# A change to a kernel

A Trainium2 kernel in Tile. Each change is traced through the code before it is run; then its result is given, and at the end why.

## The inputs

From the reference program:

~~~python
D_MODEL = 1024
BATCH = 1
SEQ = 1024
DEPTH = 1
CHUNK = 64
BAND_CHUNKS = 9
ATTN_HEADS = 8
HEAD_DIM = 64
ATTN_WIDTH = ATTN_HEADS * HEAD_DIM
POOL_WINDOWS = (2, 4, 8, 16)
POOL_GROUPS = len(POOL_WINDOWS)
POOL_WIDTH = D_MODEL // 2
POOL_GROUP_DIM = POOL_WIDTH // POOL_GROUPS
MAX_REL_DIST = 256
N_REL = 2 * MAX_REL_DIST + 1
D_FF = 2816
CONV_WIDTH = 3
N_BRANCH = 2
IN_WIDTH = 3 * ATTN_WIDTH + POOL_WIDTH + N_BRANCH * D_MODEL
EPS = 1e-6
kernel_name = "hybrid_chunk_attn_pool_sandwich"
_drawn_inputs = setup_inputs
def setup_inputs(seed: int = 0) -> dict:
    key = jax.random.key(seed)
    ks = jax.random.split(key, 20)
    f32 = jnp.float32
    def nrm(k, shape, s):
        return jax.random.normal(k, shape, f32) * s
    return {
        "x": jax.random.normal(ks[0], (BATCH, SEQ, D_MODEL), f32),
        "norm_mix_pre": 1.0 + nrm(ks[1], (DEPTH, D_MODEL), 0.05),
        "w_in": nrm(ks[2], (DEPTH, D_MODEL, IN_WIDTH), D_MODEL ** -0.5),
        "b_gate": nrm(ks[3], (DEPTH, N_BRANCH * D_MODEL), 0.01),
        "rel_bias": nrm(ks[4], (DEPTH, ATTN_HEADS, N_REL), 0.1),
        "w_attn_out": nrm(ks[5], (DEPTH, ATTN_WIDTH, D_MODEL), ATTN_WIDTH ** -0.5),
        "w_pool_group": nrm(ks[6], (DEPTH, POOL_GROUPS, POOL_GROUP_DIM, POOL_GROUP_DIM), POOL_GROUP_DIM ** -0.5),
        "pool_scale": 1.0 + nrm(ks[7], (DEPTH, POOL_WIDTH), 0.1),
        "w_pool_out": nrm(ks[8], (DEPTH, POOL_WIDTH, D_MODEL), POOL_WIDTH ** -0.5),
        "w_o": nrm(ks[9], (DEPTH, D_MODEL, D_MODEL), D_MODEL ** -0.5),
        "norm_mix_post": 1.0 + nrm(ks[10], (DEPTH, D_MODEL), 0.05),
        "norm_ffn_pre": 1.0 + nrm(ks[11], (DEPTH, D_MODEL), 0.05),
        "w_up": nrm(ks[12], (DEPTH, D_MODEL, 2 * D_FF), D_MODEL ** -0.5),
        "conv_w": nrm(ks[13], (DEPTH, CONV_WIDTH, 2 * D_FF), CONV_WIDTH ** -0.5),
        "conv_b": nrm(ks[14], (DEPTH, 2 * D_FF), 0.01),
        "w_down": nrm(ks[15], (DEPTH, D_FF, D_MODEL), D_FF ** -0.5),
        "norm_ffn_post": 1.0 + nrm(ks[16], (DEPTH, D_MODEL), 0.05),
    }
def setup_inputs(seed=0):
    import zlib
    import numpy as np
    out = dict(_drawn_inputs(seed))
    spreads = {}
    factors = {'b_gate': 8.0, 'rel_bias': 6.42, 'conv_b': 7.049}
    for name, (base, spread) in spreads.items():
        noise = np.random.default_rng([zlib.crc32(name.encode()), seed]).standard_normal(out[name].shape)
        drawn = base * np.exp(spread * noise) if base else spread * noise
        out[name] = __import__('jax').numpy.asarray(drawn.astype(out[name].dtype))
    for name, factor in factors.items():
        out[name] = (out[name] * factor).astype(out[name].dtype)
    return out
~~~

## The kernel

This version passes the check below. Parts that the changes do not touch are left out, as marked.

~~~python
from contextlib import ExitStack, nullcontext
import numpy as np
import concourse.bass as bass
import concourse.tile as tile
from concourse import mybir
from concourse._compat import with_exitstack
from concourse.masks import make_identity
F32 = mybir.dt.float32
F32R = mybir.dt.float32r
AF = mybir.ActivationFunctionType
ALU = mybir.AluOpType
PSUM = bass.MemoryType.PSUM
DRAM = bass.MemoryType.DRAM
P = 128
S = 1024
D = 1024
H = 8
DH = 64
# ... lines 19 to 22 left out
C_BGATE = 0
C_PSCALE = 16
C_CB = 20
# ... lines 26 to 28 left out
IN_PAIRS = (
# ... lines 30 to 36 left out
def trunk(ctx, tc, xn, xt, w_first, w_in, cols, gain_pre, bias, w_ao, w_pg, w_po, w_o, gains, w_up, w_dn, out):
    nc = tc.nc
    A, V, G = nc.scalar, nc.vector, nc.gpsimd
    def pool(st, name, bufs, **kw):
        if kw.get("space") is not DRAM:
            kw["reuse_waits"] = "tile"
        return st.enter_context(tc.tile_pool(name=name, bufs=bufs, **kw))
    const = pool(ctx, "const", 1)
    rawp = pool(ctx, "rawp", 6)
    wsp = pool(ctx, "wsp", 4)
    dram = ctx.enter_context(tc.tile_pool(name="dram", bufs=1, space=DRAM))
    q_d = dram.tile([4, 2, P, S], F32, name="q_d")
    k_d = dram.tile([4, 2, P, S], F32, name="k_d")
    v_d = dram.tile([4, 2, P, 1024], F32, name="v_d")
    u_d = dram.tile([4, P, S], F32, name="u_d")
    sig_d = dram.tile([16, P, S], F32, name="sig_d")
# ... lines 53 to 58 stand in the diff
    def raw_tile(name):
        return rawp.tile([P, 2048], F32, tag="raw", name=name)
    def split(hi, lo, src, eng=None):
        r = A.copy(hi, src)
        (eng or V).tensor_tensor(lo, src, hi.bitcast(F32), ALU.subtract)
        return r
    def mm3(ps, wh, wl, xh, xl, start, stop):
        n = len(wh)
        for i in range(n):
            for p, (a, b) in enumerate(((wh, xh), (wh, xl), (wl, xh))):
                nc.tensor.matmul(
                    ps, a[i], b[i],
                    start=start and i == 0 and p == 0,
                    stop=stop and i == n - 1 and p == 2,
                    skip_group_check=True,
                )
    casts = []
    def split_w(src, name, eng=None, place=None):
        if place is not None:
            wt = place()
            wh, wl = wt[:, 0], wt[:, 1]
        else:
            wh = wsp.tile([P, 4, P], F32R, tag="wh", name=f"wh_{name}")
            wl = wsp.tile([P, 4, P], F32R, tag="wl", name=f"wl_{name}")
        casts.append(split(wh, wl, src, eng))
        return wh, wl
    def half_product(raw, X, psp, name, t, tag, evict, ns=1, ws=None, place=None, eng=None):
        w = raw.rearrange("p (f q k c) -> p f q k c", f=2, q=2, k=4)
        acc = [psp.tile([P, 512], F32, tag=tag, name=f"{name}_{f}{t}") for f in range(2)]
        ws = {} if ws is None else ws
        for n in range(ns):
            c = slice(n * 512 // ns, (n + 1) * 512 // ns)
            for i in range(2):
                for f in range(2):
                    if (f, i) not in ws:
                        ws[f, i] = split_w(w[:, f, i], f"{name}_{t}{i}{f}", eng, place)
                    wh, wl = ws[f, i]
                    th, tl = X[i, t]
# ... lines 97 to 100 left out
    def operands(tp, q, X=None):
        X = X or {}
        T = {f"B{i + 1}{j + 1}": x for (i, j), x in X.items()}
        def sp(name, src, tag=None, cols=False):
            tag = tag or name
            hi = tp.tile([P, 4, 512], F32R, tag=f"{tag}h", name=f"{name}h")
# ... lines 107 to 113 left out
        def sub(o, a, b, eng):
            for c in range(2):
                s = slice(2 * c, 2 * c + 2)
                eng.tensor_tensor(o[:, s], a[:, s], b[:, s], ALU.subtract)
# ... lines 118 to 131 left out
    class Pair:
        def __init__(self, raw, T, psp, tmp, name, evict, np_=6, eng=G):
            self.early, self.seed, self.eng, self.split, self.tags = False, False, eng, {}, "mm"
            self.weights(raw)
            self.T, self.psp, self.tmp, self.name, self.evict, self.np_ = T, psp, tmp, name, evict, np_
        def weights(self, raw):
            if raw is None:
                return
            w = raw.rearrange("p (f q k c) -> p f q k c", f=2, q=2, k=4)
            self.w11, self.w12, self.w21, self.w22 = w[:, 0, 0], w[:, 0, 1], w[:, 1, 0], w[:, 1, 1]
        def st(self, n):
            return self.tmp.tile([P, 4, P], F32, tag="S", name=f"{n}_{self.name}", bufs=4)
        def pt(self, n):
            return self.tmp.tile([P, 512], F32, tag="pp", name=f"{n}_{self.name}", bufs=self.np_)
        def bank(self, n):
            return self.psp.tile([P, 512], F32, tag=n, name=f"{n}_{self.name}")
        def prep(self, n, wsrc):
            self.split[n] = split_w(wsrc, f"{n}_{self.name}")
        def prod(self, ps, wsrc, tn, start, n):
            if n not in self.split:
                self.prep(n, wsrc)
            wh, wl = self.split.pop(n)
            th, tl = self.T[tn]
            mm3(ps, [wh[:, i] for i in range(4)], [wl[:, i] for i in range(4)],
                [th[:, i] for i in range(4)], [tl[:, i] for i in range(4)], start, True)
        def first(self):
            self.s1 = self.st("s1")
            self.eng.tensor_tensor(self.s1, self.w21, self.w22, ALU.add)
        def sums(self):
            self.s2, self.s4, self.s3 = self.st("s2"), self.st("s4"), self.st("s3")
            self.eng.tensor_tensor(self.s2, self.s1, self.w11, ALU.subtract)
            self.eng.tensor_tensor(self.s4, self.w12, self.s2, ALU.subtract)
            self.eng.tensor_tensor(self.s3, self.w11, self.w21, ALU.subtract)
        def p5(self):
            self.Y = self.bank("Y")
            self.c5 = self.pt("p5")
            self.prod(self.Y, self.s1, "T1", True, "5")
            if self.early and not self.seed:
                V.tensor_tensor(self.c5, self.Y, self.c1, ALU.add)
            else:
# ... lines 172 to 177 stand in the diff
            if self.early:
                self.X = self.bank(self.tags[0])
            else:
                self.X = self.bank("X")
                self.c1 = self.pt("p1")
            self.prod(self.X, self.w11, "B11", True, "1")
            A.copy(self.c1, self.X)
        def p2(self):
            Z = self.bank(self.tags[1] if self.early else "Z")
            self.prod(Z, self.w12, "B21", True, "2")
            self.evict(0, 0, Z, self.c1)
        def p6(self):
            self.u2 = self.pt("u2")
            if self.early:
                self.X = self.bank("X")
            if self.seed:
                A.copy(self.X, self.c1)
            self.prod(self.X, self.s2, "T2", self.early and not self.seed, "6")
            if self.early and not self.seed:
                V.tensor_tensor(self.u2, self.X, self.c1, ALU.add)
            else:
                A.copy(self.u2, self.X)
        def p3(self):
            self.prod(self.Y, self.s4, "B22", False, "3")
            self.evict(0, 1, self.Y, self.u2)
        def p7(self, last):
            self.prod(self.X, self.s3, "T3", False, "7")
            if last:
                self.c7 = self.pt("p7")
                A.copy(self.c7, self.X)
            self.evict(1, 1, self.X, self.c5)
        def p4(self, last):
            X, c = (self.bank("Z"), self.c7) if last else (self.X, self.c1 if self.early and not self.seed else None)
            self.prod(X, self.w22, "T4", last, "4")
            self.evict(1, 0, X, c)
    def run_pair(pair, after, hooks=(), begun=False):
# ... lines 214 to 235 left out
    def rstd_of(r, ssq, tmp, n, off=eps):
# ... lines 237 to 240 left out
        root = A.activation(s, ssq, AF.Sqrt, scale=1.0 / D, bias=off)
        V.reciprocal(r, s)
        if n == 1:
            V.scalar_tensor_tensor(a, r, r, v, ALU.mult, ALU.mult)
        else:
            V.tensor_tensor(a, r, r, ALU.mult)
            V.tensor_tensor(a, a, v, ALU.mult)
        V.tensor_scalar(a, a, -0.5, 1.5, ALU.mult, ALU.add)
        V.tensor_tensor(r, r, a, ALU.mult)
        return root
    def transpose_to(q, src, t, ps_tile, ev="AA"):
        js = slice((t % 4) * P, (t % 4) * P + P)
        for i in range(2):
            ps = ps_tile()
            for b in range(4):
                c = (4 * i + b) * P
# ... lines 257 to 263 stand in the diff
        psp = pool(ph, "ps1", 2, space=PSUM)
        raws = {}
        def load_win(pi):
            raws[pi] = raw_tile(f"win{pi}")
            nc.sync.dma_start(raws[pi], w_in[pi])
# ... lines 269 to 287 stand in the diff
        for tag in "mYXZ":
# ... lines 289 to 331 stand in the diff
        def scales(j):
            s = slice(4 * j, 4 * j + 4)
            for t in range(4 * j, 4 * j + 4):
                A.activation(sq, xts[t], AF.Square, accum_out=ssq[:, t:t + 1])
            return rstd_of(rst[:, s], ssq[:, s], tmp, 4)
# ... lines 337 to 360 stand in the diff
                s = slice(2 * c, 2 * c + 2)
                split(hi[:, s], lo[:, s], src[:, s])
        def sub(o, a, b):
            for c in range(2):
                s = slice(2 * c, 2 * c + 2)
                V.tensor_tensor(o[:, s], a[:, s], b[:, s], ALU.subtract)
        def store_split(dst, src, eng, scale=None):
            d = tmp.tile([P, 2, 512], F32R, tag="o", bufs=4, name="hl")
            hi, lo = d[:, 0], d[:, 1]
            if scale is None:
                split(hi, lo, src)
            else:
# ... lines 373 to 418 stand in the diff
            return u
        def pooled_path(m, u):
            w = POOL_WINDOWS[m]
            src = u
            step = 1
            while step < w:
                dst = tmp.tile([P, S], F32, tag="o", bufs=4, name=f"pl{m}_{step}")
                V.tensor_copy(dst[:, :step], src[:, :step])
                V.tensor_tensor(dst[:, step:], src[:, step:], src[:, :S - step], ALU.add)
                src = dst
                step *= 2
            e = w - 1
            V.tensor_tensor(src[:, :e], src[:, :e], cv[:, C_INV:C_INV + e], ALU.mult)
            V.tensor_tensor(src[:, :e], src[:, :e], u[:, :e], ALU.subtract)
            V.scalar_tensor_tensor(src[:, e:], src[:, e:], 1.0 / w, u[:, e:], ALU.mult, ALU.subtract)
# ... lines 434 to 440 stand in the diff
            wgh = out_tile(f"wgh{m}", F32R)[:, :P]
            wgl = out_tile(f"wgl{m}", F32R)[:, :P]
            split(wgh, wgl, wg)
            for j in range(2):
                s = slice(512 * j, 512 * j + 512)
                ps = psp.tile([P, 512], F32, tag="m", name=f"mxp{m}")
                mm3(ps, [wgh], [wgl], [hi[:, s]], [lo[:, s]], True, True)
# ... lines 448 to 599 stand in the diff
    atl = ap_.tile([P, 4, S], F32R, name="atl")
    wrp = pool(atp, "wrp", 2, side="right")
    def load_block(wsrc, m, name):
        wr = wrp.tile([P, 4, P], F32, tag="wr", name=f"wr_{name}{m}")
        nc.sync.dma_start(wr, wsrc[m])
        return wr
    def out_block(wr, m, xh, xl, ps_tile, name, eng=None):
        wh, wl = split_w(wr, f"{name}{m}", eng)
        r = []
        for j in range(2):
            s = slice(512 * j, 512 * j + 512)
            ps = ps_tile(s)
            mm3(ps, [wh[:, i] for i in range(4)], [wl[:, i] for i in range(4)],
                [xh[:, i, s] for i in range(4)], [xl[:, i, s] for i in range(4)], True, True)
            r.append((s, ps))
        return r
    yas = {}
    def load_ya(m):
        st = wrp.tile([P, 2, S], F32, tag="ya", name=f"ya{m}", bufs=3)
        nc.sync.dma_start(st[:, 0], sig_d[m])
        nc.sync.dma_start(st[:, 1], tb_d[m])
        yas[m] = st[:, 0], st[:, 1], load_block(w_ao, m, "ya")
    with ExitStack() as ph:
        atn = pool(ph, "attn", 2)
# ... lines 624 to 648 stand in the diff
        def load_yb(m):
            if 2 < m < 8:
                load_wy(m)
            sg = atn.tile([P, S], F32, tag="sg", name=f"sgb{m}")
            nc.sync.dma_start(sg, sig_d[8 + m])
            ybs[m] = sg
        def scores(h, J):
            qs, kh, kl, bt = heads[h]
# ... lines 657 to 717 left out
        def values_of(h, J):
# ... lines 719 to 725 left out
            for s in slots:
                kb = 2 * J - 4 + s
# ... lines 728 to 740 left out
        def yb_units():
            for m in range(8):
                sg = ybs[m]
                wh, wl = first_yb[m] if m < 2 else split_w(wys[m], f"yb{m}", V)
                for j in range(2):
                    s = slice(512 * j, 512 * j + 512)
                    ps = psf.tile([P, 512], F32, tag="f" if m == 0 and j else "yb", name="ybp")
                    for i in (0, 2):
                        mm3(ps, [wh[:, k] for k in (i, i + 1)], [wl[:, k] for k in (i, i + 1)],
                            [mx[0][i // 2][:, k, s] for k in range(2)],
                            [mx[1][i // 2][:, k, s] for k in range(2)],
                            i == 0, i == 2)
                        if i == 2:
                            V.tensor_tensor(sg[:, s], ps, sg[:, s], ALU.mult)
                            if j:
                                nc.sync.dma_start(tb_d[m], sg)
                                if m < 6:
# ... lines 758 to 768 stand in the diff
        for i in range(2):
            pth = atn.tile([P, 6, 256], F32R, name=f"pth{i}", bufs=1)
            ptl = atn.tile([P, 6, 256], F32R, name=f"ptl{i}", bufs=1)
            for t in (pth, ptl):
                G.memset(t[:, 0, 128:256].bitcast(F32), 0.0)
                G.memset(t[:, 5, 0:128].bitcast(F32), 0.0)
            PT.append((pth, ptl))
        units = yb_units()
        NU = [2, 2, 0, 1, 0, 1, 1, 2] + [0, 1, 1, 2] * 5 + [0, 1, 1, 1, 1, 1]
        steps = [(h, J) for h in range(H) for J in range(4)]
        for i in range(len(steps) + 2):
            if 0 < i < len(steps):
                h, J = steps[i]
                if J == 0 and 0 < h < 7:
                    load_head(h + 1)
# ... lines 784 to 787 left out
            if i == 1:
                with tc.issue_after(last["pst"].ins):
                    for _ in range(NU[i]):
# ... lines 791 to 793 left out
            if i == 0:
                with tc.issue_after(last["pst"].ins):
                    for _ in range(NU[i]):
                        next(units)
            elif i > 1:
                for _ in range(NU[i]):
                    next(units, None)
            if i >= 2:
                values_of(*steps[i - 2])
        load_ya(0)
# ... lines 804 to 809 stand in the diff
    mp = pool(mixp, "mixp", 1)
    mix = [[[(mp if j else home).tile([P, 4, 512], F32R, tag=f"m{i + 1}{x}", name=f"mix{j}{i}{x}")
             for i in range(2)] for x in "hl"] for j in range(2)]
    wopa = pool(mixp, "wopa", 4)
    wo = []
    def load_wo(k2):
        raw = raw_tile(f"wo{k2}")
        nc.sync.dma_start(raw.rearrange("p (k n) -> p k n", k=2),
                          w_o[2 * k2:2 * k2 + 2].rearrange("k p n -> p k n"))
        return raw
    def split_wo(raw, wop, eng=None):
        for k in range(2):
            hi = wop.tile([P, D], F32R, tag="woh", name="woh")
            lo = wop.tile([P, D], F32R, tag="wol", name="wol")
            split(hi, lo, raw[:, k * D:(k + 1) * D], eng)
            wo.append((hi, lo))
    with ExitStack() as ph:
        psy = pool(ph, "psy", 2, space=PSUM)
        wraw = []
        for m in range(8):
# ... lines 830 to 833 left out
            sg, tb, wr = yas[m]
# ... lines 835 to 849 left out
    raws = {}
    def load_wup(g):
        raws[g] = raw_tile(f"wup{g}")
# ... lines 853 to 857 left out
    with ExitStack() as ph:
        tmp = pool(ph, "tmp4", 2, side="right")
# ... lines 860 to 867 left out
            xts[t] = tmp.tile([P, D], F32, tag="xt", name=f"xt{t}", bufs=3)
# ... lines 869 to 883 left out
        def turn(t):
            transpose_to(q, xts[t], t, lambda: pst4.tile([P, 512], F32, tag="tp4", name="tp4"))
        X = {}
        def first(i):
            hi = home.tile([P, 4, 512], F32R, tag=f"m{i + 1}h", name=f"B{i + 1}1h")
            lo = home.tile([P, 4, 512], F32R, tag=f"m{i + 1}l", name=f"B{i + 1}1l")
            for c in range(4):
                split(hi[:, c], lo[:, c], q[i, 0][:, c])
            X[i, 0] = (hi, lo)
# ... lines 893 to 926 left out
    KH = NG // 2
    CH = (range(0, 4), range(4, 8), range(8, KH))
    blk = {}
    def load_chunk(name, c, place=None):
        i, j = int(name[1]) - 1, int(name[2]) - 1
        ks = CH[c]
# ... lines 933 to 944 left out
        hi, lo = split_w(src.rearrange("p (k c) -> p k c", k=4), n)
        return hi.rearrange("p k c -> p (k c)"), lo.rearrange("p k c -> p (k c)")
    with ExitStack() as ph:
        tmp = pool(ph, "tmp5", 2)
        Tp = pool(ph, "Tp5", 1)
        psp = pool(ph, "ps5", 2, space=PSUM)
# ... lines 951 to 954 left out
            def evict(f, t, ps, add):
                if g not in hus:
                    new_hu(g)
                d = hus[g][f][:, 512 * t:512 + 512 * t]
                with tc.high_priority() if (f, t) == (1, 1) else nullcontext():
                    if add is None:
                        A.copy(d, ps)
                    else:
                        added[f, t] = V.tensor_tensor(d, ps, add, ALU.add)
# ... lines 964 to 966 left out
        def operand(name, src):
            hi, lo = Tu[name] = [Tp.tile([P, 4, 512], F32R, tag=name + x, name=name + x) for x in "hl"]
            for c in range(2):
                s = slice(2 * c, 2 * c + 2)
                split(hi[:, s], lo[:, s], src[:, s])
        def sub(o, a, b):
            for c in range(2):
                s = slice(2 * c, 2 * c + 2)
                V.tensor_tensor(o[:, s], a[:, s], b[:, s], ALU.subtract)
        def ahead(g):
            p = Pair(None, Tu, psu, tmp, f"u{g}", None, 4)
            w = Tp.tile([P, 1024], F32, tag=("T3h", "T3l", "T4h")[g - 2], name=f"w12_{g}")
            nc.sync.dma_start(w, w_up[g][:, :1024])
            p.begin(w, p.pt("p1"))
            def evict(f, t, ps, add):
                d = p.pt("p2")
                V.tensor_tensor(d, ps, add, ALU.add)
                nc.sync.dma_start(e_d[0, g - 2], d)
            def first():
                p.p1()
                nc.sync.dma_start(e_d[1, g - 2], p.c1)
            def prep(n):
                with tc.high_priority():
                    p.prep(n, p.w11 if n == "1" else p.w12)
# ... lines 991 to 1013 left out
        for at, g in enumerate(seq):
# ... lines 1015 to 1121 left out
    with ExitStack() as ph:
# ... lines 1123 to 1125 left out
        def place(shape, dt, tag, name=None):
# ... lines 1127 to 1136 left out
        p1 = dn.tile([P, 4, 512], F32, name="p1")
        p7 = dn.tile([P, 4, 512], F32, name="p7")
        X = [psd.tile([P, 512], F32, name=f"X{t}") for t in range(4)]
        Y = [psd.tile([P, 512], F32, name=f"Y{t}") for t in range(4)]
# ... lines 1141 to 1149 left out
        def prod(ps, a, b, n, start, sums=(), ks=range(KH)):
# ... lines 1151 to 1226 left out
        for t in range(4):
# ... lines 1228 to 1230 left out
            V.tensor_tensor(c12[:, t], X[t], gp[:, h[1]], ALU.mult)
            if t:
                finish(t - 1, (p1[:, t - 1], c12[:, t - 1]))
        finish(3, (p1[:, 3], c12[:, 3]))
def _layout(inp):
    a = {k: np.asarray(v) for k, v in inp.items()}
    x = a["x"][0]
    r = {}
    r["xn"] = x.reshape(8, P, D)
    r["xt"] = x.reshape(2, 512, 2, 4, P).transpose(2, 0, 4, 3, 1)
    def pairs(w, pr):
        nb = w.shape[1] // P
        w = w.reshape(2, 4, P, nb, P)
        w = w[:, :, :, np.array(pr)]
        return w.transpose(3, 2, 4, 0, 1, 5).reshape(len(pr), P, 2048)
# ... lines 1246 to 1252 stand in the diff
    cw = a["conv_w"][0].reshape(3 * 44, P)
    r["cols"] = np.concatenate([
        a["b_gate"][0].reshape(16, P),
        a["pool_scale"][0].reshape(4, P), a["conv_b"][0].reshape(44, P), cw, inv], 0).T
    r["gain_pre"] = a["norm_mix_pre"][0].reshape(8, P).T
    idx = np.clip(np.arange(P)[:, None] + 512 - np.arange(640)[None, :], -256, 256) + 256
    idx[:64, 576:] = idx[64:, :64] = 513
    r["bias"] = np.pad(a["rel_bias"][0], ((0, 0), (0, 1)), constant_values=-1e30)[:, idx]
    def blocks(w):
        return w.reshape(4, P, 8, P).transpose(2, 1, 0, 3)
# ... lines 1263 to 1265 left out
    r["w_o"] = a["w_o"][0].reshape(8, P, D)
    r["gains"] = np.concatenate([a["norm_mix_pre"], a["norm_mix_post"], a["norm_ffn_pre"], a["norm_ffn_post"]], 0)
# ... lines 1268 to 1270 left out
def kernel(**inputs):
# ... lines 1272 to 1275 left out
    for name, a in _layout(inputs).items():
        arrays[f"in_{name}"] = a
        args.append(nc.dram_tensor(f"in_{name}", a.shape, mybir.dt.from_np(a.dtype),
                                   kind="ExternalInput").ap())
    args.append(nc.dram_tensor("out_0_dram", (8, P, D), F32, kind="ExternalOutput").ap())
# ... lines 1281 to 1284 left out
~~~

## The check

Each version is built for the chip and then run in the instruction-level simulator with its race detector on. The run must end, and the outputs must be finite and agree with the reference within bounds. A version can fail by a data race, a semaphore race, a deadlock, NaN or inf, wrong values, a read of memory that it has not written, or a refusal by the build. The simulator fills memory that was never written with NaN and refuses most reads of bytes that still belong to an earlier tile. Tile gives a tile its slot at its first write; tiles of one tag take their slots in the order in which the code first writes them, while other ready work may be reordered; a deadlock over slots is found when the kernel is built. The race detector takes semaphore waits and drains, with what follows from them, as order. Queue order serves between TensorE's matmuls and transposes, except in the row-tile case below; on another engine it does not order a compute instruction's write after an earlier compute instruction's read, whatever the distance. It also counts as data races, when nothing orders them, two engines on one PSUM bank and 32-partition quadrant, reads included; two matmuls from different row tiles of one tiling mode into one bank and quadrant; and two Pool instructions in which different Q7 cores both read or both write the same 16 partitions, the cores being counted from each operand's start partition. A wait on an engine's compute instruction covers its earlier compute instructions. Most reads of SBUF or PSUM bytes last written under another tensor's name are refused, padding included.

## Change 1, to the kernel above

~~~diff
--- before.py
+++ after.py
@@ -53,6 +53,7 @@
     tb_d = dram.tile([8, P, S], F32, name="tb_d")
     x1_d = dram.tile([8, P, D], F32, name="x1_d")
     g_d = dram.tile([NG, P, S], F32, name="g_d")
+    c1_d = dram.tile([16, P, 512], F32, name="c1_d")
     e_d = dram.tile([2, 3, P, 512], F32, name="e_d")
     cv = const.tile([P, NCOL], F32, name="cv")
     ident = const.tile([P, P], F32, name="ident")
@@ -172,6 +173,8 @@
                 A.copy(self.c5, self.Y)
         def begin(self, w, c1):
             self.early, self.c1 = True, c1
+            if w is None:
+                return
             w = w.rearrange("p (q k c) -> p q k c", q=2, k=4)
             self.w11, self.w12 = w[:, 0], w[:, 1]
         def p1(self):
@@ -257,7 +260,28 @@
                 nc.tensor.transpose(ps[:, b * P:(b + 1) * P], src[:, c:c + P], ident)
             (A.copy if ev[i] == "A" else V.tensor_copy)(
                 q[i, t // 4][:, :, js], ps.rearrange("p (k n) -> p k n", k=4))
+    class Halves:
+        def __init__(self, *parts):
+            self.parts = parts
+        def __getitem__(self, at):
+            return self.parts[at[1] // 2][:, at[1] % 2]
     mx = [[], []]
+    heads, last = {}, {}
+    hdp = ExitStack()
+    hd = pool(hdp, "heads", 1)
+    def load_head(h):
+        m, e = h // 2, h % 2
+        qk = hd.tile([P, 2, S], F32R, tag=f"qk{e}", name=f"qk{h}")
+        kl = hd.tile([P, S], F32R, tag=f"kl{e}", name=f"kl{h}")
+        bt = hd.tile([P, 640], F32, tag=f"bt{e}", name=f"bt{h}")
+        qs, kh = qk[:, 0], qk[:, 1]
+        nc.sync.dma_start(qs.bitcast(F32), q_d[m].rearrange("i (r e) n -> (i r) e n", e=2)[:, e])
+        ks = k_d[m].rearrange("i (r e) n -> (i r) e n", e=2)[:, e]
+        nc.sync.dma_start(kh.bitcast(F32), ks)
+        nc.sync.dma_start(kl[0:64].bitcast(F32), ks[64:128])
+        nc.sync.dma_start(kl[64:128].bitcast(F32), ks[0:64])
+        last["load"] = nc.sync.dma_start(bt, bias[h])
+        heads[h] = qs, kh, kl, bt
     with ExitStack() as ph:
         Tp = pool(ph, "Tp1", 1)
         tmp = pool(ph, "tmp1", 2)
@@ -269,19 +293,18 @@
         def half_tile(name):
             return tmp.tile([P, 512], F32, tag="pp", bufs=6, name=name)
         def out_tile(f, dt=F32):
-            return tmp.tile([P, 512], dt, tag="hl", bufs=4, name=f)
+            return tmp.tile([P, 512], dt, tag="hl", name=f)
         def two(tag, name):
             return [Tp.tile([P, 4, 512], F32R, tag=tag + x, name=name + x) for x in "hl"]
-        XR = {(0, 0): two("T1", "XR00")}
+        XR = [(hd.tile([P, 4, 512], F32R, tag=f"qk{i}", name=f"XRh{i}"),
+               Halves(*[hd.tile([P, 2, 512], F32R, tag=f"{x}{i}", name=f"XRl{i}{x}") for x in ("kl", "bt")]))
+              for i in range(2)]
         xts = []
-        for n, tag in enumerate(("B11h", "B11l", "B21h", "B21l")):
+        for n, tag in enumerate(("T1h", "T1l", "T2h", "T2l")):
             x2 = Tp.tile([P, 2, D], F32, tag=tag, name=f"x{n}")
             xts += [x2[:, 0], x2[:, 1]]
-        XR[1, 0] = two("T2", "XR10")
         sq = Tp.tile([P, D], F32, tag="B22h", name="sq")
         Tp.tile([P, D], F32, tag="B22l", name="b22l")
-        XR[0, 1] = two("T3", "XR01")
-        XR[1, 1] = two("T4", "XR11")
         wr = [raw_tile(f"wfirst{i}").rearrange("p (k n) -> p k n", k=4) for i in range(2)]
         q = {(i, j): raw_tile(f"xq{i}{j}").rearrange("p (k n) -> p k n", k=4)
              for j in range(2) for i in range(2)}
@@ -289,43 +312,47 @@
             psp.tile([P, 512], F32, tag=tag, name=f"bank{tag}")
         gn = const.tile([P, 8], F32, name="gn")
         A.dma_start(gn, gain_pre)
+        NP = len(IN_PAIRS)
+        w12 = {}
+        def load_w12(n):
+            w12[n] = tmp.tile([P, 1024], F32, tag="o", bufs=4, name=f"w12_{n}")
+            nc.sync.dma_start(w12[n], w_in[n][:, :1024])
         for c in (slice(0, 1), slice(1, 2), slice(2, 4)):
             nc.sync.dma_start(q[0, 0][:, c], xt[0, 0][:, c])
             nc.sync.dma_start(wr[0][:, c], w_first[0][:, c])
         for c in (slice(0, 2), slice(2, 4)):
             nc.sync.dma_start(q[1, 0][:, c], xt[1, 0][:, c])
             nc.sync.dma_start(wr[1][:, c], w_first[1][:, c])
+        load_w12(4)
         for n in range(4):
             nc.sync.dma_start(xts[n], xn[n])
-        for i in range(2):
-            nc.sync.dma_start(q[i, 1], xt[i, 1])
+        nc.sync.dma_start(cv, cols)
+        load_w12(5)
+        nc.sync.dma_start(q[0, 1], xt[0, 1])
+        load_w12(6)
         for n in range(4, 8):
             nc.sync.dma_start(xts[n], xn[n])
-        nc.sync.dma_start(cv, cols)
+        load_w12(7)
+        nc.sync.dma_start(q[1, 1], xt[1, 1])
         warm = const.tile([P, 1], F32, name="warm")
         G.memset(warm, 1.0)
         A.activation(warm, warm, AF.Sqrt)
         make_identity(nc, ident)
         def gain(i, k):
             return gn[:, 4 * i + k:4 * i + k + 1]
-        def split_raw(i, j, k):
-            hi, lo = XR[i, j]
-            A.activation(hi[:, k], q[i, j][:, k], AF.Identity, scale=gain(i, k))
-            V.scalar_tensor_tensor(lo[:, k], q[i, j][:, k], gain(i, k), hi[:, k].bitcast(F32),
+        def split_raw(i, k):
+            hi, lo = XR[i]
+            A.activation(hi[:, k], q[i, 0][:, k], AF.Identity, scale=gain(i, k))
+            V.scalar_tensor_tensor(lo[:, k], q[i, 0][:, k], gain(i, k), hi[:, k].bitcast(F32),
                                    ALU.mult, ALU.subtract)
-        ws, acc = {}, {}
-        def split_first(i, k):
-            place = (lambda: tmp.tile([P, 2, 4, P], F32R, tag="o", name="w0s", bufs=4)) if i == 0 else None
-            ws[i, k] = split_w(wr[i][:, k].rearrange("p (b c) -> p b c", b=4), f"first{i}{k}", None, place)
-        def bank(b, t, tag):
-            acc[b, t] = psp.tile([P, 512], F32, tag=tag, name=f"i_{b}{t}")
-        def products(bs, t, i, k):
-            wh, wl = ws[i, k]
-            th, tl = XR[i, t]
+        def products(acc, i, k):
+            place = None if i else lambda: Tp.tile([P, 2, 4, P], F32R, tag=("T3h", "T3l", "T4h", "T4l")[k], name="w0s")
+            wh, wl = split_w(wr[i][:, k].rearrange("p (b c) -> p b c", b=4), f"first{i}{k}", None, place)
+            th, tl = XR[i]
             for p, (w, x) in enumerate(((wh, th), (wh, tl), (wl, th))):
-                for b in bs:
-                    nc.tensor.matmul(acc[b, t], w[:, b], x[:, k], start=i == k == p == 0,
-                                     stop=i == 1 and k == 3 and p == 2, skip_group_check=True)
+                for b in range(4):
+                    nc.tensor.matmul(acc[b], w[:, b], x[:, k], start=k == p == 0,
+                                     stop=k == 3 and p == 2, skip_group_check=True)
         ssq = tmp.tile([P, 8], F32, tag="ssq", name="ssq", bufs=1)
         rst = tmp.tile([P, 8], F32, tag="rst", name="rst", bufs=1)
         Rb = {}
@@ -337,24 +364,16 @@
         def spread(j):
             bc = tmp.tile([P, 4, P], F32, tag="S", name=f"bc{j}", bufs=4)
             V.tensor_copy(bc, rst[:, 4 * j:4 * j + 4].unsqueeze(2).to_broadcast([P, 4, P]))
-            ps = psp.tile([P, 512], F32, tag="m", name=f"rps{j}")
+            ps = psp.tile([P, 512], F32, tag="mX"[j == 0], name=f"rps{j}")
             for t in range(4):
                 nc.tensor.transpose(ps[:, t * P:(t + 1) * P], bc[:, t], ident)
-            Rb[j] = out_tile(f"R{j}")
+            Rb[j] = out_tile(f"R{j}") if j else tmp.tile([P, 512], F32, name="R0", bufs=1)
             A.copy(Rb[j], ps)
         def normalise(i, j):
             for k in range(4):
                 x = q[i, j][:, k]
                 V.scalar_tensor_tensor(x, x, gain(i, k), Rb[j], ALU.mult, ALU.mult)
-        def evict_first(pi, t):
-            for f in range(2):
-                b = IN_PAIRS[pi][f]
-                d = half_tile(f"d{b}_{t}")
-                V.tensor_tensor(d, acc[2 * pi + f, t], Rb[t], ALU.mult)
-                c = C_BGATE + b - 16
-                A.activation(d, d, AF.Sigmoid, bias=cv[:, c:c + 1])
-                A.dma_start(sig_d[b - 16][:, 512 * t:512 * t + 512], d)
-        T = {}
+        T = {"B11": XR[0], "B21": XR[1]}
         def operand(name, src):
             hi, lo = T[name] = two(name, name)
             for c in range(2):
@@ -373,46 +392,44 @@
                 A.activation(hi, src, AF.Copy, scale=scale)
                 V.scalar_tensor_tensor(lo, src, scale, hi.bitcast(F32), ALU.mult, ALU.subtract)
             eng.dma_start(dst.rearrange("a p n -> p a n"), d.bitcast(F32))
+        vds = []
+        def put(fb, f, t, d, src):
+            b = fb[f]
+            s = slice(512 * t, 512 * t + 512)
+            eng = G if t + f and fb == IN_PAIRS[-1] or (fb, f, t) == (IN_PAIRS[-2], 1, 0) else nc.sync
+            if b < 4:
+                store_split(q_d[b][:, :, s], d, eng, DH ** -0.5)
+            elif b < 8:
+                store_split(k_d[b - 4][:, :, s], d, eng)
+            elif b < 12:
+                vds.append((b, t, d))
+            elif b < 16:
+                nc.sync.dma_start(u_d[b - 12][:, s], d)
+            else:
+                c = C_BGATE + b - 16
+                A.activation(d, src, AF.Sigmoid, bias=cv[:, c:c + 1])
+                A.dma_start(sig_d[b - 16][:, s], d)
         def evict_in(fb):
             def evict(f, t, ps, add):
-                b = fb[f]
-                s = slice(512 * t, 512 * t + 512)
-                if 8 <= b < 12:
-                    if b not in vds:
-                        vds[b] = tmp.tile([P, S], F32, tag="o", bufs=4, name=f"vd{b}")
-                    d = vds[b][:, s]
-                else:
-                    d = half_tile(f"d{b}_{t}")
+                d = half_tile(f"d{fb[f]}_{t}")
                 if add is not None:
                     V.tensor_tensor(d, ps, add, ALU.add)
-                elif b < 16:
+                elif fb[f] < 16:
                     A.copy(d, ps)
                 if (f, t, fb) == (1, 1, IN_PAIRS[-4]):
                     A.activation(warm, d[:, :1], AF.Exp, scale=0.0)
-                eng = G if fb == IN_PAIRS[-1] or (fb, f, t) == (IN_PAIRS[-2], 1, 0) else nc.sync
-                if b < 4:
-                    store_split(q_d[b][:, :, s], d, eng, DH ** -0.5)
-                elif b < 8:
-                    store_split(k_d[b - 4][:, :, s], d, eng)
-                elif b < 12:
-                    pass
-                elif b < 16:
-                    nc.sync.dma_start(u_d[b - 12][:, s], d)
-                else:
-                    c = C_BGATE + b - 16
-                    A.activation(d, ps if add is None else d, AF.Sigmoid, bias=cv[:, c:c + 1])
-                    A.dma_start(sig_d[b - 16][:, s], d)
+                put(fb, f, t, d, ps if add is None else d)
             return evict
-        def values(b):
-            for t in range(2):
+        def values():
+            for b, t, d in vds:
                 pv = psp.tile([P, 512], F32, tag="m", name="vps")
                 for i in range(4):
-                    c = 512 * t + i * P
-                    nc.tensor.transpose(pv[:, i * P:(i + 1) * P], vds[b][:, c:c + P], ident)
+                    nc.tensor.transpose(pv[:, i * P:(i + 1) * P], d[:, i * P:(i + 1) * P], ident)
                 pv = pv.rearrange("p (k h d) -> p k h d", k=4, h=2)
                 vt = tmp.tile([P, 4, 2, 2, DH], F32R, tag="o", bufs=4, name="vt")
                 split(vt[:, :, :, 0, :], vt[:, :, :, 1, :], pv)
                 nc.sync.dma_start(v_d[b - 8, t], vt.bitcast(F32).rearrange("p k h a d -> p (k h a d)"))
+            vds.clear()
         def pooled_load(m):
             u = tmp.tile([P, S], F32, tag="o", name=f"u{m}", bufs=4)
             nc.sync.dma_start(u, u_d[m])
@@ -434,7 +451,7 @@
             hi = tmp.tile([P, S], F32R, tag="o", bufs=4, name=f"pdh{m}")
             lo = tmp.tile([P, S], F32R, tag="o", bufs=4, name=f"pdl{m}")
             split(hi, lo, src)
-            return hi, lo
+            return m, hi, lo
         def pooled_out(m, hi, lo):
             wg = tmp.tile([P, P], F32, tag="S", bufs=4, name=f"wg{m}")
             nc.sync.dma_start(wg, w_pg[m])
@@ -448,152 +465,136 @@
                 mo = half_tile(f"mo{m}")
                 A.activation(mo, ps, AF.Identity, scale=cv[:, C_PSCALE + m:C_PSCALE + m + 1])
                 split(*(mx[x][m // 2][:, m % 2, s] for x in range(2)), mo)
-        def pair_in(n, eng=G):
-            p = Pair(raws.get(n), T, psp, tmp, f"i{n}", evict_in(IN_PAIRS[n]), 6, eng or G)
-            return p
         first_yb = []
         def split_yb(m):
             wr = tmp.tile([P, 4, P], F32, tag="S", name=f"wr_yb{m}", bufs=4)
             (G if m else nc.sync).dma_start(wr, w_po[m])
             first_yb.append(split_w(wr, f"yb{m}", V))
-        vds, pd = {}, None
-        for pi, fb in enumerate(IN_PAIRS):
+        pairs = []
+        def begin(n):
+            p = Pair(None, T, psp, tmp, f"i{n}", None, 6, V if n < 3 else G)
+            p.begin(w12.get(n), half_tile(f"c1_{n}"))
+            p.seed = True
+            p.tags = ("XY", "YZ", "XZ", "Ym")[n - 4 if n < 6 else 2 + n % 2]
+            def evict(f, t, ps, add):
+                d = half_tile(f"d{IN_PAIRS[n][0]}_0")
+                V.tensor_tensor(d, ps, add, ALU.add)
+                V.tensor_tensor(d, d, Rb[0], ALU.mult)
+                put(IN_PAIRS[n], 0, 0, d, d)
+            p.evict = evict
+            pairs.append(p)
+            return p
+        def keep_p1(n):
+            A.dma_start(c1_d[n], pairs[n].c1)
+        def turn(n):
+            p = pairs[n]
+            p.weights(raws[n])
+            p.c1 = tmp.tile([P, 512], F32, tag="c1", name=f"c1b_{n}", bufs=1)
+            nc.sync.dma_start(p.c1, c1_d[n])
+            V.tensor_tensor(p.c1, p.c1, Rb[0], ALU.mult)
+            p.evict = evict_in(IN_PAIRS[n])
+            return p
+        acc = [[psp.tile([P, 512], F32, tag=tag, name=f"first{i}{b}") for b, tag in enumerate(t)]
+               for i, t in enumerate(("XXYY", "ZZmm"))]
+        with tc.manual_schedule(engines={nc.scalar.engine}):
+            for i in range(2):
+                for k in range(4):
+                    split_raw(i, k)
+                    products(acc[i], i, k)
+            for n in range(4):
+                A.copy(begin(n).c1, acc[0][n])
+            begin(4)
+            pairs[4].prep("1", pairs[4].w11)
+            pairs[4].prep("2", pairs[4].w12)
+            for n in range(4):
+                keep_p1(n)
+            scales(0)
+        pairs[4].p1()
+        keep_p1(4)
+        spread(0)
+        pairs[4].p2()
+        for n in range(4):
+            pairs[n].evict(0, 0, acc[1][n], pairs[n].c1)
+        load_win(0)
+        load_win(1)
+        extra = {
+            5: (lambda: normalise(0, 0), lambda: scales(1)),
+            6: (lambda: spread(1), lambda: normalise(0, 1)),
+            7: (lambda: sub(q[0, 0], q[0, 1], q[0, 0]),),
+            8: (lambda: operand("T1", q[0, 0]), lambda: normalise(1, 1)),
+            9: (lambda: sub(q[0, 0], q[1, 1], q[0, 0]),),
+            10: (lambda: operand("T2", q[0, 0]),),
+            11: (lambda: operand("B22", q[1, 1]),),
+            12: (lambda: normalise(1, 0), lambda: sub(q[0, 1], q[1, 1], q[0, 1])),
+            13: (lambda: operand("T3", q[0, 1]),),
+            14: (lambda: sub(q[1, 0], q[1, 0], q[0, 0]),),
+        }
+        for n in range(5, NP):
+            if n + 3 < NP:
+                load_w12(n + 3)
+            p = begin(n)
+            with tc.high_priority():
+                p.prep("1", p.w11)
+            p.p1()
+            keep_p1(n)
+            with tc.high_priority():
+                p.prep("2", p.w12)
+            p.p2()
+            values()
+            for x in extra.get(n, ()):
+                x()
+        values()
+        pair, nxt, third = turn(0), turn(1), pairs[2]
+        pair.first()
+        pair.sums()
+        with tc.high_priority():
+            pair.prep("5", pair.s1)
+            pair.prep("6", pair.s2)
+        pair.p5()
+        nxt.first()
+        with tc.high_priority():
+            nxt.prep("5", nxt.s1)
+        pair.prep("3", pair.s4)
+        nxt.p5()
+        pair.prep("7", pair.s3)
+        pair.p6()
+        nxt.sums()
+        pair.p3()
+        operand("T4", q[1, 0])
+        nxt.p6()
+        nxt.prep("3", nxt.s4)
+        nxt.p3()
+        pair.p7(False)
+        load_win(2)
+        load_win(3)
+        turn(2)
+        third.first()
+        nxt.p7(False)
+        third.sums()
+        pair.p4(False)
+        third.p5()
+        nxt.p4(False)
+        pair, pd = third, None
+        for pi in range(2, NP):
+            fb = IN_PAIRS[pi]
             for n in (pi + 1, pi + 2):
-                if n < len(IN_PAIRS) and n not in raws and pi >= 1 and (pi < 8 or n == pi + 1):
+                if n < NP and n not in raws and (pi < 9 or n == pi + 1):
                     load_win(n)
-            if pi in (9, 11):
+            if pi in (7, 11):
                 for x in range(2):
                     mx[x].append(rawp.tile([P, 2, S], F32R, tag="raw", name=f"mx{x}{pi}"))
-            u = pooled_load(pi - 8) if 8 <= pi < 12 else None
-            if pi == 0:
-                kk = [(i, k) for i in range(2) for k in range(4)]
-                for b, tag in enumerate("XXYY"):
-                    bank(b, 0, tag)
-                with tc.manual_schedule(engines={nc.scalar.engine}):
-                    for i, k in kk:
-                        split_raw(i, 0, k)
-                        split_first(i, k)
-                        if (i, k) != kk[-1]:
-                            products(range(4), 0, i, k)
-                    load_win(2)
-                    load_win(3)
-                    scales(0)
-                    for k in range(4):
-                        split_raw(0, 1, k)
-                    spread(0)
-                    products(range(4), 0, 1, 3)
-                    for k in range(4):
-                        split_raw(1, 1, k)
-                    root = scales(1)
-                for b in range(2):
-                    bank(b, 1, "Z")
-                with tc.issue_after(root.ins):
-                    evict_first(1, 0)
-                    evict_first(0, 0)
-                for i in range(2):
-                    normalise(i, 0)
-                for n, (i, k) in enumerate(kk):
-                    products(range(2), 1, i, k)
-                    if n == 4:
-                        spread(1)
-                for b in (2, 3):
-                    bank(b, 1, "Y")
-                for b in (2, 3):
-                    for i, k in kk:
-                        products((b,), 1, i, k)
-            elif pi == 1:
-                pair, nxt = pair_in(2, V), pair_in(3, V)
-                wh = []
-                for n in (4, 5):
-                    w = tmp.tile([P, 1024], F32, tag="o", bufs=4, name=f"w12_{n}")
-                    nc.sync.dma_start(w, w_in[n][:, :1024])
-                    c = out_tile(f"c1_{n}")
-                    wh.append((w, c))
-                early = []
-                for n in range(2):
-                    p = pair_in(4 + n, None if n else V)
-                    p.begin(*wh[n])
-                    early.append(p)
-                e4, e5 = early
-                operand("B11", q[0, 0])
-                pair.prep("1", pair.w11)
-                operand("B21", q[1, 0])
-                pair.p1()
-                evict_first(0, 1)
-                pair.prep("2", pair.w12)
-                pair.p2()
-                with tc.high_priority():
-                    nxt.prep("1", nxt.w11)
-                for i in range(2):
-                    normalise(i, 1)
-                nxt.p1()
-                evict_first(1, 1)
-                sub(q[0, 0], q[0, 1], q[0, 0])
-                with tc.high_priority():
-                    nxt.prep("2", nxt.w12)
-                with tc.high_priority():
-                    e4.prep("1", e4.w11)
-                nxt.p2()
-                with tc.high_priority():
-                    operand("T1", q[0, 0])
-                with tc.high_priority():
-                    e4.prep("2", e4.w12)
-                e4.p1()
-                with tc.high_priority():
-                    e5.prep("1", e5.w11)
-                e4.p2()
-                pair.first()
-                sub(q[0, 0], q[1, 1], q[0, 0])
-                with tc.high_priority():
-                    e5.prep("2", e5.w12)
-                operand("T2", q[0, 0])
-                e5.p1()
-                e5.p2()
-                pair.sums()
-                with tc.high_priority():
-                    pair.prep("5", pair.s1)
-                operand("B22", q[1, 1])
-                with tc.high_priority():
-                    pair.prep("6", pair.s2)
-                pair.p5()
-                nxt.first()
-                with tc.high_priority():
-                    nxt.prep("5", nxt.s1)
-                pair.prep("3", pair.s4)
-                sub(q[0, 1], q[1, 1], q[0, 1])
-                nxt.p5()
-                pair.prep("7", pair.s3)
-                pair.p6()
-                nxt.sums()
-                pair.p3()
-                operand("T3", q[0, 1])
-                nxt.p6()
-                nxt.prep("3", nxt.s4)
-                sub(q[1, 0], q[1, 0], q[0, 0])
-                nxt.p3()
-                operand("T4", q[1, 0])
-                pair.p7(False)
-                load_win(4)
-                e4.weights(raws[4])
-                e4.first()
-                nxt.p7(False)
-                e4.sums()
-                pair.p4(False)
-                e4.p5()
-                nxt.p4(False)
-                pair = e4
-            elif pi > 3:
-                after = e5 if pi == 4 else pair_in(pi + 1) if pi + 1 < len(IN_PAIRS) else None
-                if after is not None and after.early:
-                    after.weights(raws[pi + 1])
-                run_pair(pair, after, {"p6": lambda: split_yb(0), "p7": lambda: split_yb(1)} if after is None else (), pi < 6)
-                pair = after
-            if 7 <= pi < 9:
-                for b in IN_PAIRS[pi - 1]:
-                    values(b)
+            m = {6: 0, 8: 1, 10: 2, 12: 3}.get(pi)
+            u = None if m is None else pooled_load(m)
+            after = turn(pi + 1) if pi + 1 < NP else None
+            run_pair(pair, after,
+                     {"p6": lambda: split_yb(0), "p7": lambda: split_yb(1)} if after is None else (), True)
+            pair = after
+            values()
             if pd is not None:
-                pooled_out(pi - 9, *pd)
-            pd = pooled_path(pi - 8, u) if u is not None else None
+                pooled_out(*pd)
+            pd = None if u is None else pooled_path(m, u)
+        load_head(0)
+        load_head(1)
     atp = ExitStack()
     ap_ = pool(atp, "atp", 1, side="right")
     ath = ap_.tile([P, 4, S], F32R, name="ath")
@@ -624,25 +625,13 @@
         psS = pool(ph, "psS", 2, space=PSUM)
         psT = pool(ph, "psT", 2, space=PSUM)
         psf = pool(ph, "psf", 1, space=PSUM)
-        vvs, heads, ybs, wys, last = {}, {}, {}, {}, {}
+        vvs, ybs, wys = {}, {}, {}
         psf.tile([P, 512], F32, tag="f", name="bankf")
         def load_pair(m):
             vv = rawp.tile([P, 8, 2, 2, DH], F32R, tag="raw", name=f"vv{m}")
             nc.sync.dma_start(vv.bitcast(F32).rearrange("p (t k) h a d -> p t (k h a d)", t=2),
                               v_d[m].rearrange("t p n -> p t n"))
             vvs[m] = vv
-        def load_head(h):
-            m, e = h // 2, h % 2
-            qs, kh, kl, bt = [
-                atn.tile([P, n], t, tag=f"{x}{h % 2}", name=f"{x}{h}", bufs=1)
-                for x, n, t in (("qs", S, F32R), ("kh", S, F32R), ("kl", S, F32R), ("bt", 640, F32))]
-            nc.sync.dma_start(qs.bitcast(F32), q_d[m].rearrange("i (r e) n -> (i r) e n", e=2)[:, e])
-            ks = k_d[m].rearrange("i (r e) n -> (i r) e n", e=2)[:, e]
-            nc.sync.dma_start(kh.bitcast(F32), ks)
-            nc.sync.dma_start(kl[0:64].bitcast(F32), ks[64:128])
-            nc.sync.dma_start(kl[64:128].bitcast(F32), ks[0:64])
-            last["load"] = nc.sync.dma_start(bt, bias[h])
-            heads[h] = qs, kh, kl, bt
         def load_wy(m):
             wys[m] = atn.tile([P, 4, P], F32, tag="wy", name=f"wr_yb{m}")
             nc.sync.dma_start(wys[m], w_po[m])
@@ -758,11 +747,9 @@
                                     load_yb(m + 2)
                         yield
         with tc.high_priority():
-            load_head(0)
             load_yb(0)
             pend = {0: scores(0, 0)}
         load_pair(0)
-        load_head(1)
         load_yb(1)
         load_wy(2)
         PT = []
@@ -804,6 +791,7 @@
         load_ya(1)
         for _ in units:
             pass
+    hdp.close()
     upp = ExitStack()
     home = pool(upp, "home", 1)
     mixp = ExitStack()
@@ -1246,7 +1234,7 @@
     w_in = a["w_in"][0].copy()
     n = 8 * P
     w_in[:, :n] = w_in[:, :n].reshape(D, 8, 2, DH).transpose(0, 1, 3, 2).reshape(D, n)
-    r["w_first"] = w_in.reshape(2, 4, P, -1, P)[:, :, :, np.array(IN_PAIRS[:2]).ravel()].transpose(
+    r["w_first"] = w_in.reshape(2, 4, P, -1, P)[:, :, :, np.array(IN_PAIRS[:4])[:, 0]].transpose(
         0, 2, 1, 3, 4).reshape(2, P, 4, 512)
     r["w_in"] = pairs(w_in, IN_PAIRS)
     inv = np.broadcast_to((1.0 / np.arange(1, 17)).astype(np.float32)[:, None], (16, P))
~~~

### Trace

1. Hunks in order.
 - New DRAM `c1_d` [16,P,512]; `begin` accepts `w is None`.
 - `Halves`, `heads`/`last`, pool `hd` (tags `qk*`, `kl*`, `bt*`) and `load_head` move ahead of the first phase.
 - `XR` lives in `hd`; `xts` sit in T1h, T1l, T2h, T2l; B11/B21 leave `Tp1`; `hl` drops to 2 buffers.
 - `w12` tiles use tag `o`; `w0s` uses T3h to T4l; `products` makes p1 and p2 of pairs 0 to 3 in separate groups.
 - `spread(0)` uses bank X and tile `R0`.
 - `put`, `values`, `begin`, `keep_p1`, `turn` (tag `c1`, bufs=1), the `extra` table and a main loop from pair 2.
 - Attention loses its head tiles; `hdp.close()` follows it; `w_first` picks block 0 of four pairs.

2. First-phase SBUF, per partition. Before: raw 6×8=48 KiB, wsp 16, Tp1 7×16=112, tmp pp 12 + hl 8 + o 16 + S 8 = 44; total 220 KiB plus small tiles. After: 48, 16, Tp1 5×16=80, heads 2×(8+4+4)=32, tmp pp 12 + hl 4 + o 16 + S 8 + R0 2 + c1 2 = 44; total 220. The Trainium skill gives 224 KiB active and about 208 after descriptor scratch; the passing version already holds 220, so the full scratch is evidently not deducted in this build. No growth. In attention the heads took 2×14.5=29 KiB and now take 32, `bt` padded to 4 KiB. Its visible pools total about 194 KiB, with some `attn` tiles left out; 3 KiB is small growth.

3. Pool nesting: `hd` opens on the left before `Tp1`; `Tp1`/`tmp1` close with `ph`; `atp` and `wrp` are on the right; `attn` closes before `hdp.close()`; `home` opens after. The left side is a proper stack.

4. Layout. `reshape(2,4,P,-1,P)[..., np.array(IN_PAIRS[:4])[:,0]]` gives (i,k,p,4,c), transposed to (i,p,k,b,c). Half 0 meets `XR[0]`, half 1 meets `XR[1]`: p1 = w11·B11 and p2 = w12·B21. `w_in[n][:, :1024]` is f=0 with q=0,1, the same two blocks. `Halves` is indexed only as `[:, k]` with integer k 0..3: k=3 gives part 1, column 1. `split_raw` writes each `k` before `products` reads it.

5. Scaling. B11/B21 hold x·gain without the token factor. Early eviction does `(ps + c1)*Rb[0]`, right for token half 0. `keep_p1` stores the unscaled c1, and `turn` multiplies the reloaded one by `Rb[0]`, matching T1 to T4 built from normalised q. The extras give T1=q01−q00 (7), T2=q11−T1 (9), B22 (11), T3=q11−q01 (12,13), q10−T2 (14), T4 later. Normalisation precedes each: q00 at 5, q01 at 6, q11 at 8, q10 at 12. `xts` 4..7 in T2 are read by `scales(1)` at n=5, before operand T2 at 10; `sq` in B22h is also finished then.

6. Does the seeded accumulation work? `seed=True` makes `p6` do `A.copy(self.X, self.c1)` and then matmuls with start False. The Trainium skill (PSUM) says ScalarE writes do not touch `has_written`, and a matmul without `first_mm` adds only where the bit is set. `spread(0)` places four transposes in an X bank; if each starts a group, three column blocks could be left with clear bits. But n=6,8,10,12,14 have tags "XZ", so p1 writes all 512 columns with start True in X, five times over two rotating banks. Both X banks have every bit set by pair 0's `p6`; later p6, p7, p4 only set bits. X becomes p1+p6, then +p7, then, unless `last` is true, +p4. `p5` takes the else branch, so c5 is plain p5: (0,1) is p5+p3+u2, (1,1) is X+c5, (1,0) is X alone, or Z+c7 where `p4` is called with `last` true. The algebra holds.

7. PSUM slots: first groups fill XXYY and ZZmm, one bank each. Pair 4 takes X then Y after the c1 copies; rps0 takes the other X; pair 5 takes Y and Z, Z freed by pair 0's eviction. Nothing waits on a later holder.

8. Tag `o`, 4 slots. First writes: w12_4..7, then stores from pair 4 and pairs 0..3 when w12_4 is freed by `prep`. At n=5 w12_8 comes; w12_5 is consumed before its eviction. So three weights (n+1..n+3) are held beside one rotating store or `vt`. At n=15 none remain. In the main loop, u plus stores, or hi/lo plus stores, leave at least one slot; `pooled_path` peaks at u, src, hi, lo, with u finished by then.

9. Tag `pp`, 6 slots: c1_0..3, c1_4, d_4 fill it. d_0 takes the slot of c1_4, which needs only its store and the add. d_1 takes c1_0 after its use. The old `values` loop shows pairs 6 and 7 hold the v blocks; their d tiles now wait in `vds`. In the main loop that is c5, u2, d01, d11, next c5, d10: six, with c5 and u2 released on the way. The body of `run_pair` is left out, so its exact order is unseen; the prologue's order fits.

10. Tag `c1` has one buffer, yet `turn(0)` and `turn(1)` are both written before `p6`. Is that a cycle? c1b_1's load waits for `A.copy(self.X, self.c1)` in pair 0's `p6`. That needs preps 5 and 6, raws[0] and T2, none of which needs c1b_1. The first consumer of c1b_1 is `nxt.p6`, after `pair.p6`. In the loop `turn(pi+1)` likewise waits on pair pi's `p6`. Other ready work may pass the blocked load, so no cycle arises.

11. wsp and S: first weights of half 1 use four wh slots; pair 4's preps reuse those of k=0,1 after their matmuls, whose ACT inputs precede them in the manual order. Later preps 5,6 / 5b / 3,7 never exceed four live. S in pair 0: s1,s2,s4,s3; nxt.s1 follows prep 5, nxt sums follow preps 6, 3, 7.

12. raw, 6 slots: wfirst×2 and q×4; win0/1 take the wfirst slots; win2/3 take q slots after extras 11 to 14. At pi=7: wins 7,8,9 plus two mx; at pi=11: wins 11,12 plus four mx, exactly six; win13 waits for pair 11 only. `hl`: R1 dies at n=8; then wgh/wgl use both slots per m.

13. Pooled inputs: m=0 now loads at pi=6, when pairs up to 5 are stored. The old load at pi=8 needed u block 0 by pair 7, and pairs 6 and 7 are v, so it lies in a pair up to 5. For m=1 at pi=8 the bound becomes pair 7; `IN_PAIRS` is left out, but u occupies two pairs' worth of blocks and is evidently early. m=2 and m=3 load no earlier. mx appended at 7 and 11 precede `pooled_out(0)` and `pooled_out(2)`.

14. `load_head(0)` overwrites XR after p2 of n=15, its last reader; q_d and k_d loads follow all stores in program order, as tracked DRAM tiles. `bt` reads only its 640 written columns. `c1_d[n]` is stored for n=0..4 and 5..15 before `turn(n)` loads it.

15. Weighing: the riskiest new access is the seeded X bank; it closes on p1's full-width `self.prod(self.X, self.w11, "B11", True, "1")` for even n. The single `c1` buffer is next and closes on `p6` order. Remaining doubt is in unseen `run_pair`, `IN_PAIRS` and attention space. The forecast is a pass.

Verdict before the run: it passes the check (chance of passing: 78 in 100).

### Result

The version passed the check.

## Why change 1 passed

A near version deadlocked:

~~~text
DeadlockException: Deadlock detected!
Tile w0s_163 (needed by I-164, InstTensorCopy from kernel.py::63) is waiting for a slot of tag 'o' of pool 'tmp1' (bufs=4); all of that tag's slots are held by w12_4_123, w12_5_130, w12_6_133, w12_7_139.
Tile win0_400 (needed by I-401, InstDMACopy from kernel.py::285) is waiting for a slot of tag 'raw' of pool 'rawp' (bufs=6); all of that tag's slots are held by wfirst0_101, wfirst1_102, xq00_103, xq01_105, xq10_104, xq11_106.
Tile hd0_1_2995 (needed by I-3000, InstDMACopy from kernel.py::276) is waiting for a slot of tag 'h1' of pool 'heads' (bufs=1); all of that tag's slots are held by XR01_93.
[cut]
~~~

From that version to this one (the hunks that bear on the fault; 4 others are left out):

~~~diff
--- before.py
+++ after.py
@@ -338,5 +347,5 @@
                                    ALU.mult, ALU.subtract)
         def products(acc, i, k):
-            place = (lambda: tmp.tile([P, 2, 4, P], F32R, tag="o", name="w0s", bufs=4)) if k < 2 and i == 0 else None
+            place = None if i else lambda: Tp.tile([P, 2, 4, P], F32R, tag=("T3h", "T3l", "T4h", "T4l")[k], name="w0s")
             wh, wl = split_w(wr[i][:, k].rearrange("p (b c) -> p b c", b=4), f"first{i}{k}", None, place)
             th, tl = XR[i]
~~~

The easiest place to break was the slot for the first split weights, `w0s`. This version writes four of them, for half 0, and also loads `w12_4` to `w12_7` ahead of them in the code, into tag `o` with `bufs=4`.

The stated rule decides it: tiles of one tag are first written in code order. In the near version `w0s` for `k < 2` used tag `o`. Its message says `w0s_163` waits while `w12_4_123`, `w12_5_130`, `w12_6_133` and `w12_7_139` hold all four slots. `w12_4` is released only after `pairs[4].prep("1", ...)` and `prep("2", ...)`, which follow all the `products` calls inside `tc.manual_schedule(engines={nc.scalar.engine})`, so their ScalarE copies come after those that write `w0s`. The `raw` and `h1` waits in the message are likely consequences.

The line that prevents this is `lambda: Tp.tile([P, 2, 4, P], F32R, tag=("T3h", "T3l", "T4h", "T4l")[k], name="w0s")`. Each tag receives one `w0s`, and those tags stay vacant otherwise until `operand("T3", q[0, 1])` in `extra` 13 and the later `operand("T4", q[1, 0])`, long after the half 0 matmuls. `xts` were moved to T1 and T2, so they do not compete.

The kernel before the change also put `w0s` in `o`, but it loaded `w12_4` and `w12_5` only at `pi == 1`.

On a chip. No chip run of this version is shown, and a pass in the simulator leaves that open.

The trace in hindsight. The forecast was right, but the step nearest the real risk, step 8, is incomplete. It lists `w12_4..7` as first users of `o` and never asks why `w0s` must be elsewhere; step 1 only names its new tags, and no step follows them to T3 and T4's next writes. Step 8's "stores from pair 4 and pairs 0..3" is also wrong: pairs 0..3 hold gate blocks, which `put` sends to `sig_d`, and pair 4 a u block, which it sends to `u_d`, both without a tile of tag `o`.

Step 10: "That needs preps 5 and 6, raws[0] and T2" is false: `A.copy(self.X, self.c1)` needs only the scaled c1 and a bank X; the product comes after it. The same step's "The first consumer of c1b_1 is `nxt.p6`" is false too: `V.tensor_tensor(p.c1, p.c1, Rb[0], ALU.mult)` in `turn` reads it first. The conclusion stands.

Step 14 names the wrong last reader for `load_head(0)`: that call overwrites `XR[0]`, last read by p1 of n=15, while p2 reads `XR[1]`, which `load_head(1)` overwrites. The order it concludes still holds.

Step 6's bit argument holds, and step 2's 220 KiB recounts on both sides.

Step 13's place of u block 1 and step 9's `run_pair` order rested on left-out lines, as did the attention space in step 2. The pass settles these for the check.

To carry over. When a change prefetches tiles into a tag earlier in the code, list the tag's first writes in code order against `bufs` and, where the prefetched tiles fill all of the tag's slots, check that no tile needed before their release shares it; here `w0s` had to leave `o` once four `w12` loads stood before it.
